# A change to a kernel

A Trainium2 kernel in Tile. Each change is traced through the code before it is run; then its result is given, and at the end why.

## The inputs

From the reference program:

~~~python
D_MODEL = 2048
BATCH = 1
SEQ = 256
DEPTH = 2
MEM_TOKENS = 256
EPS = 1e-6
ROPE_THETA = 10000.0
Q_BLOCK = 128
MLA_HEADS = D_MODEL // 256
QK_NOPE_DIM = 128
QK_ROPE_DIM = 64
QK_HEAD_DIM = QK_NOPE_DIM + QK_ROPE_DIM
V_HEAD_DIM = 128
Q_LORA_RANK = D_MODEL // 4
KV_LORA_RANK = D_MODEL // 8
MLA_WIDTH = MLA_HEADS * V_HEAD_DIM
CONV_WIDTH = D_MODEL // 4
CONV_K = 3
MEM_HEADS = 4
MEM_HEAD_DIM = D_MODEL // 16
MEM_WIDTH = MEM_HEADS * MEM_HEAD_DIM
MIX_WIDTH = MLA_WIDTH + CONV_WIDTH + MEM_WIDTH
IN_SPLITS = (Q_LORA_RANK, KV_LORA_RANK, QK_ROPE_DIM, CONV_WIDTH, CONV_WIDTH, CONV_WIDTH, MEM_WIDTH, MIX_WIDTH)
IN_COLS = Q_LORA_RANK + KV_LORA_RANK + QK_ROPE_DIM + 3 * CONV_WIDTH + MEM_WIDTH + MIX_WIDTH
DEPTH_2 = 1
GRID_W = 64
CTX_LEN = 256
N_MIXERS = 3
N_MOD = 6
MLP_HIDDEN = 4 * D_MODEL
NORM_EPS = 1e-6
FNET_GROUPS = 8
FNET_GROUP_DIM = D_MODEL // FNET_GROUPS
HGRN_EXPAND = 128
HGRN_HEADS = D_MODEL // HGRN_EXPAND
HGRN_DK = HGRN_EXPAND
HGRN_CHUNK = 16
def setup_inputs(seed=0):
    out = dict(first_inputs(seed))
    for name, value in second_inputs(seed + 1).items():
        if name != "x":
            out[name + "_2"] = value
    return out
def setup_inputs(seed=0):
    import zlib
    import numpy as np
    out = dict(_drawn_inputs(seed))
    spreads = {}
    factors = {'q_norm_g': 8.0, 'kv_norm_g': 8.0, 'mem_norm_g': 8.0, 'b_mod_2': 6.4, 'norm_g_2': 4.31}
    for name, (base, spread) in spreads.items():
        noise = np.random.default_rng([zlib.crc32(name.encode()), seed]).standard_normal(out[name].shape)
        drawn = base * np.exp(spread * noise) if base else spread * noise
        out[name] = __import__('jax').numpy.asarray(drawn.astype(out[name].dtype))
    for name, factor in factors.items():
        out[name] = (out[name] * factor).astype(out[name].dtype)
    return out
~~~

## The kernel

This version passes the check below.

~~~python
import math
from contextlib import ExitStack
import numpy as np
import concourse.bass as bass
import concourse.tile as tile
from concourse import mybir
from concourse.masks import make_identity
F32 = mybir.dt.float32
F32R = mybir.dt.float32r
I32 = mybir.dt.int32
AF = mybir.ActivationFunctionType
ALU = mybir.AluOpType
AX = mybir.AxisListType
P = 128
D = 2048
S = 256
KD = D // P
EPS = 1e-6
NH = 8
QD = 192
SLOTS = 23
COL_Q, COL_KV, COL_GB, COL_GC, COL_X, COL_QM, COL_G = 0, 512, 832, 1344, 1856, 2368, 2880
def inv_freq():
    f = np.float32
    return (f(1.0) / (f(10000.0) ** (np.arange(0, 64, 2, dtype=f) / f(64)))).astype(f).reshape(1, 32)
def half_turns():
    m = np.zeros((P, P), np.float32)
    for i in range(P):
        m[i + 32 if i % 64 < 32 else i - 32, i] = -1.0 if i % 64 < 32 else 1.0
    return m
def fourier_tables():
    i = np.arange(256)
    ang = 2.0 * np.pi * ((i[:, None] * i[None, :]) % 256) / 256.0
    c, s = np.cos(ang), np.sin(ang)
    a = np.concatenate([c[:, :128], s[:, :128]], axis=1)
    a[:, 128] = c[:, 128]
    return np.stack([a, c, s]).astype(np.float32)
def two_pi_parts():
    rest, parts = 2.0 * math.pi, []
    for _ in range(3):
        e = math.floor(math.log2(rest))
        q = 2.0 ** (e - 7)
        parts.append(math.floor(rest / q) * q)
        rest -= parts[-1]
    parts.append(rest)
    return parts
class Block:
    def __init__(self, tc, a, ctx):
        self.tc, self.nc, self.a = tc, tc.nc, a
        pool = lambda name, bufs, **k: ctx.enter_context(tc.tile_pool(name=name, bufs=bufs, **k))
        self.const = pool("const", 1)
        self.main = pool("main", SLOTS)
        self.wp = pool("wp", 1)
        self.tmp = pool("tmp", 1)
        self.ps = pool("ps", 4, space=bass.MemoryType.PSUM)
        self.n = 0
    def nm(self, s):
        self.n += 1
        return f"{s}_{self.n}"
    def slot(self, shape, dt=F32):
        return self.main.tile(shape, dt, tag="s4", name=self.nm("s4"))
    def t(self, tag, bufs, shape, dt=F32):
        return self.tmp.tile(shape, dt, tag=tag, name=self.nm(tag), bufs=bufs)
    def half(self, shape, dt=F32):
        return self.t("g2", 8, shape, dt)
    def t1(self, shape):
        return self.t("t1", 2, shape)
    def small(self, shape, dt=F32):
        return self.t("sm", 16, shape, dt)
    def acc(self):
        return self.ps.tile([P, 512], F32, tag="acc", name=self.nm("acc"), bufs=4)
    def hs(self):
        return self.ps.tile([P, 512], F32, tag="hs", name=self.nm("hs"), bufs=2)
    def tp(self):
        return self.ps.tile([P, 512], F32, tag="tp", name=self.nm("tp"), bufs=2)
    def spread(self):
        self.flip = not getattr(self, "flip", False)
        return self.tp() if self.flip else self.acc()
    def wsplit(self, src, heads=False):
        nc = self.nc
        shp = list(src.shape)
        n = int(np.prod(shp[1:]))
        raw = self.wp.tile([P, 1024], F32, tag="wr", name=self.nm("wr"), bufs=3)
        hi = self.wp.tile([P, 1024], F32R, tag="wh", name=self.nm("wh"), bufs=4)
        lo = self.wp.tile([P, 1024], F32R, tag="wl", name=self.nm("wl"), bufs=4)
        def view(t):
            t = t[:, :n]
            return t.rearrange("p (a b) -> p a b", a=shp[1])
        nc.sync.dma_start(view(raw), src)
        if heads:
            cut = lambda t, a, b: view(t)[:, :, a:b].rearrange("p k (h c) -> p k h c", h=2)
            full = view(raw).rearrange("p k (h c) -> p k h c", h=2)
            for a, b, part in ((0, 2 * P, full[:, :, :, 0:P]), (2 * P, 2 * QD, full[:, :, :, P:QD])):
                nc.scalar.copy(cut(hi, a, b), part)
                nc.vector.tensor_sub(cut(lo, a, b), part, cut(hi, a, b).bitcast(F32))
        else:
            nc.scalar.copy(hi[:, :n], raw[:, :n])
            nc.vector.tensor_sub(lo[:, :n], raw[:, :n], hi[:, :n].bitcast(F32))
        self.wmod_tick()
        return view(hi), view(lo)
    def mm_tok(self, o, tb, act, wh, wl, first, last):
        nc = self.nc
        xh, xl = (act[:, h, tb * P:(tb + 1) * P] for h in range(2))
        nc.tensor.matmul(o, xh, wh, start=first, stop=False)
        nc.tensor.matmul(o, xh, wl, start=False, stop=False)
        nc.tensor.matmul(o, xl, wh, start=False, stop=last)
    def gemm_tok(self, pairs, wsrc, n, evac):
        ps = [self.acc() for _ in range(2)]
        for i, at in enumerate(pairs):
            hi, lo = self.wsplit(wsrc(i))
            for k in range(2):
                for tb in range(2):
                    self.mm_tok(ps[tb][:, :n], tb, at[:, k], hi[:, k, :], lo[:, k, :], i + k == 0,
                                i == len(pairs) - 1 and k == 1)
        for tb in range(2):
            evac(tb, ps[tb][:, :n])
    def gemm_tok_quads(self, pairs, ks, w3, c0, evac, after=None):
        tiles, n = [], 2 * len(pairs)
        ps = [self.acc()[:, :256] for _ in range(2)]
        def step(tb, i):
            if i // 4 == len(tiles):
                base = min(ks[i // 2])
                tiles.append((base, self.wsplit(w3[:, base:base + 4, c0:c0 + 256])))
            base, (hi, lo) = tiles[i // 4]
            k = ks[i // 2][i % 2] - base
            self.mm_tok(ps[tb], tb, pairs[i // 2][:, i % 2], hi[:, k], lo[:, k], i == 0, i == n - 1)
        if after is None:
            for i in range(n):
                for tb in range(2):
                    step(tb, i)
            for tb in range(2):
                evac(tb, ps[tb])
        else:
            for tb in range(2):
                step(tb, 0)
            for tb in range(2):
                for i in range(1, n):
                    step(tb, i)
                evac(tb, ps[tb])
                after(tb)
    def mm_feat(self, ps, wh, wl, act, first, last):
        nc = self.nc
        def a():
            nc.tensor.matmul(ps, wh, act.rearrange("p h t -> p (h t)"), start=first, stop=last)
        def b():
            nc.tensor.matmul(ps[:, S:], wl, act[:, 0, :], start=False, stop=False)
        if last and not first:
            b()
            a()
        else:
            a()
            b()
    def fold(self, ps, dst=None):
        nc = self.nc
        t = self.t("tf", 3, [P, S])
        nc.scalar.copy(t, ps[:, S:])
        dst = t if dst is None else dst
        nc.vector.tensor_tensor(dst, ps[:, :S], t, op=ALU.add)
        return dst
    def gemm_feat(self, at, w3, c0, evac):
        ps = [self.acc() for _ in range(2)]
        nk = 2 * len(at)
        for i in range(nk // 4):
            hi, lo = self.wsplit(w3[:, 4 * i:4 * i + 4, c0:c0 + 256])
            for kk in range(4):
                k = 4 * i + kk
                for b in range(2):
                    self.mm_feat(ps[b], hi[:, kk, b * P:(b + 1) * P], lo[:, kk, b * P:(b + 1) * P],
                                 at[k // 2][:, k % 2], k == 0, k == nk - 1)
        for b in range(2):
            evac(b, ps[b])
    def rstd(self, ss, n):
        nc = self.nc
        w = ss.shape[-1]
        v = self.small([P, w])
        r = self.small([P, w])
        nc.vector.tensor_scalar(v, ss, 1.0 / n, EPS, op0=ALU.mult, op1=ALU.add)
        nc.gpsimd.tensor_tensor(r, v, self.mhalf[:, :w], op=ALU.pow)
        return r
    def square_sum(self, out, src):
        j = self.t("jk", 1, [P, 512], mybir.dt.bfloat16)
        self.nc.scalar.activation(j[:, :src.shape[-1]], src, AF.Square, accum_out=out)
    def sum_rstd(self, ss, n):
        s = self.small([P, 2])
        self.nc.vector.tensor_reduce(out=s, in_=ss, axis=AX.X, op=ALU.add)
        return self.rstd(s, n)
    def block_rstd(self, ss, n):
        s = self.small([P, 1])
        self.nc.vector.tensor_reduce(out=s, in_=ss, axis=AX.X, op=ALU.add)
        return self.rstd(s, n)
    def across(self, r):
        nc = self.nc
        ps = self.tp()
        for tb in range(2):
            dg = self.t1([P, P])
            nc.vector.tensor_scalar(dg, self.ident, r[:, tb:tb + 1], None, op0=ALU.mult)
            nc.tensor.matmul(ps[:, tb * P:(tb + 1) * P], self.ones, dg, start=True, stop=True)
        rb = self.t("rb", 1, [P, S])
        nc.scalar.copy(rb, ps[:, :S])
        return rb
    def split_into(self, dst, src):
        self.nc.scalar.copy(dst[0], src)
        self.nc.vector.tensor_sub(dst[1], src, dst[0].bitcast(F32))
    def transpose_scaled(self, cols, nk, g):
        nc = self.nc
        out = []
        for kp in range(nk // 2):
            ps = self.spread()
            for j in range(2):
                for tb in range(2):
                    o = j * S + tb * P
                    nc.tensor.transpose(ps[:, o:o + P], cols(tb, 2 * kp + j), self.ident)
            at = self.slot([P, 2, 2, S], F32R)
            for j in range(2):
                k = 2 * kp + j
                src = ps[:, j * S:(j + 1) * S]
                nc.scalar.activation(at[:, j, 0, :], src, AF.Copy, scale=g[:, k:k + 1])
                nc.vector.scalar_tensor_tensor(at[:, j, 1, :], in0=src, scalar=g[:, k:k + 1],
                                               in1=at[:, j, 0, :].bitcast(F32), op0=ALU.mult, op1=ALU.subtract)
            out.append(at)
        return out
    def transposed_block(self, x, tb, r, put):
        nc = self.nc
        for c in range(4):
            xs = self.half([P, 512])
            nc.scalar.activation(xs, x[:, tb, c * 512:(c + 1) * 512], AF.Copy, scale=r)
            ps = self.spread()
            for j in range(4):
                nc.tensor.transpose(ps[:, j * P:(j + 1) * P], xs[:, j * P:(j + 1) * P], self.ident)
            put(c, ps)
    def setup(self):
        nc, a, c = self.nc, self.a, self.const
        self.ident = c.tile([P, P], F32, name="ident")
        make_identity(nc, self.ident)
        self.ones = c.tile([P, P], F32, name="ones")
        nc.vector.memset(self.ones, 1.0)
        self.mhalf = c.tile([P, 2], F32, name="mhalf")
        nc.vector.memset(self.mhalf, -0.5)
        self.ones_r = c.tile([P, P], F32R, name="ones_r")
        nc.vector.tensor_copy(self.ones_r, self.ones)
        self.rot = c.tile([P, P], F32, name="rot")
        nc.scalar.dma_start(self.rot, a["rot"])
        self.col = {}
        def bring(items, name):
            n = sum(s.shape[0] for _, s in items)
            r = self.t1([P, P])
            at = 0
            for key, s in items:
                nc.scalar.dma_start(r[at:at + s.shape[0], :], s)
                at += s.shape[0]
            ps = self.tp()
            nc.tensor.transpose(ps[:, :n], r[:n, :], self.ident[:n, :n])
            t = c.tile([P, n], F32, name=name)
            nc.vector.tensor_copy(t, ps[:, :n])
            at = 0
            for key, s in items:
                self.col[key] = t[:, at:at + s.shape[0]]
                at += s.shape[0]
        self.bring = bring
    def rope(self):
        nc, a, c = self.nc, self.a, self.const
        pi = self.small([P, 2], I32)
        nc.scalar.dma_start(pi, a["positions"].rearrange("o (b p) -> p (o b)", p=P))
        fr = self.t1([P, 32])
        nc.scalar.dma_start(fr, a["inv_freq"].to_broadcast([P, 32]))
        pf = self.small([P, 2])
        nc.vector.tensor_copy(pf, pi)
        ang = self.t1([P, 2, 32])
        for tb in range(2):
            nc.vector.tensor_scalar(ang[:, tb], fr, pf[:, tb:tb + 1], None, op0=ALU.mult)
        magic = 1.5 * 2.0 ** 23
        parts = two_pi_parts()
        w = self.half([P, 4, 2, 32])
        big, near, turn, r = (w[:, i] for i in range(4))
        def nearest(dst, src, unit):
            nc.vector.tensor_scalar(dst, src, 1.0 / unit, magic, op0=ALU.mult, op1=ALU.add)
            nc.vector.tensor_scalar(dst, dst, magic, None, op0=ALU.subtract)
        def less(dst, k, unit, src):
            nc.vector.scalar_tensor_tensor(dst, in0=k, scalar=-unit, in1=src, op0=ALU.mult, op1=ALU.add)
        nearest(big, ang, 2.0 * math.pi * 8192)
        less(near, big, 8192 * parts[0], ang)
        for p in parts[1:]:
            less(near, big, 8192 * p, near)
        nearest(turn, near, 2.0 * math.pi)
        less(r, big, 8192 * parts[0], ang)
        less(r, turn, parts[0], r)
        for p in parts[1:]:
            less(r, big, 8192 * p, r)
            less(r, turn, p, r)
        lim = 3.1415925
        nc.vector.tensor_scalar(r, r, lim, -lim, op0=ALU.min, op1=ALU.max)
        nc.vector.scalar_tensor_tensor(near, in0=r, scalar=-1.0, in1=r, op0=ALU.mult, op1=ALU.max)
        nc.vector.tensor_scalar(near, near, -1.0, math.pi / 2, op0=ALU.mult, op1=ALU.add)
        rep = self.half([P, 2, 2, 4, 32])
        for f, src in ((0, near), (1, r)):
            nc.scalar.activation(rep[:, f, :, 0], src, AF.Sin)
            for i in range(1, 4):
                nc.vector.tensor_copy(rep[:, f, :, i], rep[:, f, :, 0])
        ps = self.tp()
        for f in range(2):
            for tb in range(2):
                nc.tensor.transpose(ps[:, (2 * f + tb) * P:(2 * f + tb + 1) * P],
                                    rep[:, f, tb].rearrange("p a b -> p (a b)"), self.ident)
        self.table = c.tile([P, 2, S], F32, name="table")
        nc.scalar.copy(self.table.rearrange("p a b -> p (a b)"), ps)
    def rotate(self, dst, z):
        nc = self.nc
        ps = self.tp()
        nc.tensor.matmul(ps[:, :S], self.rot, z, start=True, stop=True)
        t = self.t1([P, S])
        nc.vector.tensor_tensor(t, ps[:, :S], self.table[:, 1], op=ALU.mult)
        nc.vector.tensor_tensor(dst, z, self.table[:, 0], op=ALU.mult)
        nc.vector.tensor_tensor(dst, dst, t, op=ALU.add)
    def wmod_init(self):
        nc, a = self.nc, self.a
        t = self.small([P, KD])
        self.cs = self.const.tile([P, KD], F32, name="cs")
        nc.scalar.activation(t, self.col["c"], AF.Tanh, scale=0.5)
        nc.vector.tensor_scalar(self.cs, self.col["c"], 0.5, None, op0=ALU.mult)
        nc.vector.scalar_tensor_tensor(self.cs, in0=t, scalar=1.0, in1=self.cs, op0=ALU.add, op1=ALU.mult)
        self.wm3 = a["w_mod_2"][0].rearrange("(k p) n -> p k n", p=P)
        self.mod = {}
        self.rate = 0.0
        self.credit = 0.0
        self.wm_done = 0
        self.wm_gen = self.wmod_steps()
        for i in (0, 1, 3, 4):
            self.mod[i] = self.const.tile([P, KD], F32, name=f"mod{i}")
    def wmod_steps(self):
        nc, a = self.nc, self.a
        for i in (1, 0, 4, 3, 2, 5):
            if i in (2, 5):
                self.mod[i] = self.row_gain(a["norm_g_2"][0, 1:2] if i == 2 else a["norm_g_2"][0, 3:4])
            for h in range(2):
                c0 = i * D + h * 1024
                acc = self.wp.tile([P, 1024], F32, tag="wma", name=self.nm("wma"), bufs=1)
                for k in range(KD):
                    w = self.wp.tile([P, 1024], F32, tag="wmr", name=self.nm("wmr"), bufs=2)
                    nc.sync.dma_start(w, self.wm3[:, k, c0:c0 + 1024])
                    if k == 0:
                        nc.vector.tensor_scalar(acc, w, self.cs[:, 0:1], None, op0=ALU.mult)
                    else:
                        nc.vector.scalar_tensor_tensor(acc, in0=w, scalar=self.cs[:, k:k + 1], in1=acc,
                                                       op0=ALU.mult, op1=ALU.add)
                    if k < KD - 1:
                        yield
                if i in (2, 5):
                    b = self.wp.tile([P, 1024], F32, tag="wmr", name=self.nm("wmr"), bufs=2)
                    nc.sync.dma_start(b[0:1, :], a["b_mod_2"][:, c0:c0 + 1024])
                    nc.vector.tensor_tensor(acc[0:1, :], acc[0:1, :], b[0:1, :], op=ALU.add)
                    hi = self.wp.tile([P, 1024], F32R, tag="wh", name=self.nm("wh"), bufs=4)
                    lo = self.wp.tile([P, 1024], F32R, tag="wl", name=self.nm("wl"), bufs=4)
                    self.split_into((hi, lo), acc)
                    for j in range(2):
                        ps = self.tp()
                        nc.tensor.matmul(ps, self.ones_r, hi[:, j * 512:(j + 1) * 512], start=True, stop=False)
                        nc.tensor.matmul(ps, self.ones_r, lo[:, j * 512:(j + 1) * 512], start=False, stop=True)
                        g = self.mod[i][2 * h + j]
                        nc.vector.tensor_tensor(g, ps, g, op=ALU.mult)
                else:
                    ps = self.tp()
                    for j in range(8):
                        nc.tensor.matmul(ps[:, j:j + 1], acc[:, j * P:(j + 1) * P], self.ones[:, 0:1],
                                         start=True, stop=True)
                    bc = self.col["b0" if i < 2 else "b1"]
                    b0 = (i % 3) * KD + 8 * h
                    nc.vector.tensor_tensor(self.mod[i][:, 8 * h:8 * h + 8], ps[:, :8], bc[:, b0:b0 + 8], op=ALU.add)
                yield
    def wmod_tick(self):
        self.credit = min(self.credit + self.rate, 2.0)
        while self.credit >= 1.0 and self.wm_done < self.limit:
            self.credit -= 1.0
            self.wmod_until(self.wm_done + 1)
    def wmod_until(self, n):
        while self.wm_done < n:
            next(self.wm_gen, None)
            self.wm_done += 1
    def row_gain(self, row):
        ts = [self.slot([P, 1024]) for _ in range(2)]
        parts = [ts[c // 2][:, (c % 2) * 512:(c % 2 + 1) * 512] for c in range(4)]
        for c in range(4):
            self.nc.sync.dma_start(parts[c], row[:, c * 512:(c + 1) * 512].to_broadcast([P, 512]))
        return parts
    def project(self, x, pairs, w3, ks, gain, og=None, then=None, tail=None, before_last=None, hold=False):
        nc = self.nc
        fresh = og is None
        if fresh:
            og = [self.slot([P, 2, 512]) for _ in range(4)]
        ss, sx = self.small([P, 2, 5]), self.small([P, 2, 4])
        ready, done = [], [0]
        def evac(c, off, tb, ps):
            n = ps.shape[-1]
            o = og[c][:, tb, off:off + n]
            if not fresh:
                nc.vector.tensor_tensor(o, ps, o, op=ALU.add)
                ps = o
            i = c + (off > 0)
            self.square_sum(ss[:, tb, i:i + 1], ps)
            nc.vector.tensor_tensor(o, ps, gain[c][:, off:off + n], op=ALU.mult)
        def after(tb):
            r = self.block_rstd(ss[:, tb], D)
            for c in range(4):
                xc = x[:, tb, c * 512:(c + 1) * 512]
                nc.vector.scalar_tensor_tensor(xc, in0=og[c][:, tb, :], scalar=r, in1=xc, op0=ALU.mult, op1=ALU.add)
                if tail is None:
                    self.square_sum(sx[:, tb, c:c + 1], xc)
                else:
                    tail(tb, c, xc)
            if then is not None:
                ready.append(self.block_rstd(sx[:, tb], D))
                if tb == 1 or not hold:
                    while done[0] < len(ready):
                        then(done[0], ready[done[0]])
                        done[0] += 1
        for c in range(3):
            self.gemm_tok(pairs, lambda i: w3[:, ks[i][0]:ks[i][1] + 1:ks[i][1] - ks[i][0], c * 512:(c + 1) * 512],
                          512, lambda tb, ps: evac(c, 0, tb, ps))
        self.gemm_tok_quads(pairs, ks, w3, 1536, lambda tb, ps: evac(3, 0, tb, ps))
        if before_last is not None:
            before_last()
        self.gemm_tok_quads(pairs, ks, w3, 1792, lambda tb, ps: evac(3, 256, tb, ps), after)
    def head(self, qk, scale, v, evac):
        nc = self.nc
        sc = self.hs()
        for qb in range(2):
            o = sc[:, qb * S:(qb + 1) * S]
            for i, (q, k) in enumerate(qk):
                nc.tensor.matmul(o, q[:, qb * P:(qb + 1) * P], k, start=(i == 0), stop=(i == len(qk) - 1))
        m = self.small([P, 2])
        nc.vector.tensor_reduce(out=m, in_=sc.rearrange("p (a b) -> p a b", a=2), axis=AX.X, op=ALU.max)
        nc.vector.tensor_scalar(m, m, -scale, None, op0=ALU.mult)
        p = self.t("hp", 2, [P, 2, S])
        rs = self.small([P, 2])
        for qb in range(2):
            nc.scalar.activation(p[:, qb], sc[:, qb * S:(qb + 1) * S], AF.Exp, bias=m[:, qb:qb + 1], scale=scale,
                                 accum_out=rs[:, qb:qb + 1])
        nc.vector.reciprocal(rs, rs)
        for qb in range(2):
            nc.vector.tensor_scalar(p[:, qb], p[:, qb], rs[:, qb:qb + 1], None, op0=ALU.mult)
        ps = self.hs()
        for kc in range(2):
            for qb in range(2):
                o = kc * S + qb * P
                nc.tensor.transpose(ps[:, o:o + P], p[:, qb, kc * P:(kc + 1) * P], self.ident)
        pt = self.t("ht", 1, [P, 2, S])
        nc.scalar.copy(pt.rearrange("p a b -> p (a b)"), ps)
        out = self.hs()
        for kc in range(2):
            nc.tensor.matmul(out[:, :S], v(kc), pt[:, kc], start=(kc == 0), stop=(kc == 1))
        evac(out[:, :S])
    def gated(self, y, j, out, gate):
        nc = self.nc
        t = self.t("tg", 2, [P, S])
        nc.vector.scalar_tensor_tensor(t, in0=out, scalar=0.5, in1=gate, op0=ALU.mult, op1=ALU.mult)
        self.split_into((y[:, j, 0, :], y[:, j, 1, :]), t)
    def gate_group(self, at, w3, c0, dst):
        nc = self.nc
        def evac(b, ps):
            z = self.fold(ps, dst[:, b])
            th = self.t("tt", 1, [P, S])
            nc.scalar.activation(th, z, AF.Tanh, scale=0.5)
            nc.vector.scalar_tensor_tensor(z, in0=th, scalar=1.0, in1=z, op0=ALU.add, op1=ALU.mult)
        self.gemm_feat(at, w3, c0, evac)
    def memory_transposed(self, l):
        nc, a = self.nc, self.a
        mem = a["mem"][0].rearrange("(b p) n -> p b n", p=P)
        ss = self.small([P, 2, 4])
        at = []
        for c in range(4):
            mt = self.wp.tile([P, 1024], F32, tag="wr", name=self.nm("wr"), bufs=3)
            mt = mt.rearrange("p (b n) -> p b n", b=2)
            nc.sync.dma_start(mt, mem[:, :, c * 512:(c + 1) * 512])
            k0 = l * KD + 4 * c
            at += self.transpose_scaled(lambda tb, k: mt[:, tb, k * P:(k + 1) * P], 4, self.col["mem"][:, k0:k0 + 4])
            for tb in range(2):
                self.square_sum(ss[:, tb, c:c + 1], mt[:, tb, :])
        r = self.sum_rstd(ss, D)
        return at, r, self.across(r)
    def memory(self, l, at, r, rb):
        nc, a = self.nc, self.a
        mk = self.slot([P, 4, S])
        wk = a["w_mk"][l].rearrange("(k p) n -> p k n", p=P)
        wv = a["w_mv"][l].rearrange("(k p) n -> p k n", p=P)
        for g in range(2):
            def evac(b, ps):
                z = self.fold(ps, mk[:, 2 * g + b])
                nc.vector.tensor_tensor(z, z, rb, op=ALU.mult)
            self.gemm_feat(at, wk, g * 256, evac)
        mv = self.slot([P, 2, 512])
        self.gemm_tok(at, lambda i: wv[:, 2 * i:2 * i + 2, :], 512,
                      lambda tb, ps: nc.scalar.activation(mv[:, tb], ps, AF.Copy, scale=r[:, tb:tb + 1]))
        return mk, mv
    def layer_input(self, l, x):
        nc = self.nc
        at = []
        g = self.col["pre"][:, l * KD:(l + 1) * KD]
        def take(tb, r):
            if not at:
                at.extend(self.slot([P, 2, 2, S], F32R) for _ in range(8))
            e = slice(tb * P, (tb + 1) * P)
            def put(q, ps):
                for j in range(4):
                    k = 4 * q + j
                    hi, lo = (at[k // 2][:, k % 2, h, e] for h in range(2))
                    src = ps[:, j * P:(j + 1) * P]
                    nc.scalar.activation(hi, src, AF.Copy, scale=g[:, k:k + 1])
                    nc.vector.scalar_tensor_tensor(lo, in0=src, scalar=g[:, k:k + 1], in1=hi.bitcast(F32),
                                                   op0=ALU.mult, op1=ALU.subtract)
            self.transposed_block(x, tb, r, put)
        return at, take
    def layer(self, l, at, mk, mv):
        nc, a = self.nc, self.a
        wi = a["w_in"][l].rearrange("(k p) n -> p k n", p=P)
        def latent(c0, n, rank, key, nk):
            z = self.slot([P, 2, n])
            sq = self.small([P, 2])
            def evac(tb, ps):
                nc.scalar.copy(z[:, tb], ps)
                self.square_sum(sq[:, tb:tb + 1], z[:, tb, 0:rank])
            self.gemm_tok(at, lambda i: wi[:, 2 * i:2 * i + 2, c0:c0 + n], n, evac)
            rz = self.rstd(sq, rank)
            for tb in range(2):
                nc.scalar.activation(z[:, tb, 0:rank], z[:, tb, 0:rank], AF.Copy, scale=rz[:, tb:tb + 1])
            return z, lambda: self.transpose_scaled(lambda tb, k: z[:, tb, k * P:(k + 1) * P], nk,
                                                    self.col[key][:, nk * l:nk * l + nk])
        zq, make_ql = latent(COL_Q, 512, 512, "q", 4)
        zk, make_kl = latent(COL_KV, 320, 256, "kv", 2)
        qm = self.slot([P, 4, S])
        for g in range(2):
            self.gemm_feat(at, wi, COL_QM + g * 256, lambda b, ps: self.fold(ps, qm[:, 2 * g + b]))
        ql = make_ql()
        kl = make_kl()
        kd = self.t1([P, 2, 2, 64])
        for i in range(2):
            nc.gpsimd.tensor_copy(kd[:, :, i, :], zk[:, :, 256:320])
        ps = self.tp()
        for tb in range(2):
            nc.tensor.transpose(ps[:, tb * P:(tb + 1) * P], kd[:, tb].rearrange("p a b -> p (a b)"), self.ident)
        kz = self.t1([P, S])
        nc.scalar.copy(kz, ps[:, :S])
        kpe = self.t("kpe", 1, [P, S])
        self.rotate(kpe, kz)
        y = {}
        def mem_pair(g):
            gt = self.half([P, 2, S])
            self.gate_group(at, wi, COL_G + 1536 + g * 256, gt)
            y[6 + g] = self.slot([P, 2, 2, S], F32R)
            for j in range(2):
                h = 2 * g + j
                self.head([(qm[:, h], mk[:, h])], P ** -0.5, lambda kc: mv[:, kc, h * P:(h + 1) * P],
                          lambda out: self.gated(y[6 + g], j, out, gt[:, j]))
        wq = a["w_uq"][l].rearrange("(k p) n -> p k n", p=P)
        wkv = a["w_ukv"][l].rearrange("(k p) n -> p k n", p=P)
        def lift(g):
            qn, kn, vt = (self.half([P, 2, S]) for _ in range(3))
            qpe = self.t("qpe", 2, [P, S])
            ps = [self.acc() for _ in range(3)]
            for i in range(2):
                hi, lo = self.wsplit(wq[:, 2 * i:2 * i + 2, 2 * g * QD:(2 * g + 2) * QD], heads=True)
                for kk in range(2):
                    act, first, last = ql[i][:, kk], i + kk == 0, i + kk == 2
                    for j in range(3):
                        e = slice(j * P, (j + 1) * P)
                        self.mm_feat(ps[j], hi[:, kk, e], lo[:, kk, e], act, first, last)
            for j in range(2):
                self.fold(ps[j], qn[:, j])
            self.rotate(qpe, self.fold(ps[2]))
            ps = [self.acc() for _ in range(2)]
            pv = self.tp()
            hi, lo = (t.rearrange("p k (h c) -> p k h c", c=P)
                      for t in self.wsplit(wkv[:, :, g * 512:(g + 1) * 512]))
            for kk in range(2):
                for j in range(2):
                    self.mm_feat(ps[j], hi[:, kk, 2 * j], lo[:, kk, 2 * j], kl[0][:, kk], kk == 0, kk == 1)
            for tb in range(2):
                o = pv[:, tb * S:(tb + 1) * S].rearrange("p (a b) -> p a b", a=2)
                for kk in range(2):
                    xh, xl = (kl[0][:, kk, h, tb * P:(tb + 1) * P] for h in range(2))
                    wh, wl = hi[:, kk, 1::2], lo[:, kk, 1::2]
                    nc.tensor.matmul(o, xh, wh, start=(kk == 0), stop=False)
                    nc.tensor.matmul(o, xh, wl, start=False, stop=False)
                    nc.tensor.matmul(o, xl, wh, start=False, stop=(kk == 1))
            for j in range(2):
                self.fold(ps[j], kn[:, j])
            nc.scalar.copy(vt.rearrange("p a b -> p (a b)"), pv)
            return qn, qpe, kn, vt
        def main_pair(g, parts):
            qn, qpe, kn, vt = parts
            gt = self.half([P, 2, S])
            self.gate_group(at, wi, COL_G + g * 256, gt)
            y[g] = self.slot([P, 2, 2, S], F32R)
            for j in range(2):
                e = slice(64 * j, 64 * j + 64)
                self.head([(qn[:, j], kn[:, j]), (qpe[e], kpe[e])], QD ** -0.5,
                          lambda kc: vt[:, kc, j * P:(j + 1) * P],
                          lambda out: self.gated(y[g], j, out, gt[:, j]))
        cw = self.col["conv"][:, 12 * l:12 * l + 12]
        def conv_half(g):
            gz = self.half([P, 2, S])
            u = self.t("u", 1, [P, 2, S + 2])
            nc.gpsimd.memset(u[:, :, 0:1], 0.0)
            nc.gpsimd.memset(u[:, :, S + 1:S + 2], 0.0)
            self.gemm_feat(at, wi, COL_GC + g * 256, lambda b, ps: self.fold(ps, gz[:, b]))
            def evac_u(b, ps):
                t = self.fold(ps)
                nc.vector.tensor_tensor(u[:, b, 1:S + 1], t, gz[:, b], op=ALU.mult)
            self.gemm_feat(at, wi, COL_X + g * 256, evac_u)
            cv = self.half([P, 2, S])
            for b in range(2):
                w = lambda j: cw[:, 4 * j + 2 * g + b:4 * j + 2 * g + b + 1]
                nc.vector.tensor_scalar(cv[:, b], u[:, b, 0:S], w(0), None, op0=ALU.mult)
                for j in (1, 2):
                    nc.vector.scalar_tensor_tensor(cv[:, b], in0=u[:, b, j:j + S], scalar=w(j), in1=cv[:, b],
                                                   op0=ALU.mult, op1=ALU.add)
            def evac_b(b, ps):
                t = self.fold(ps)
                nc.vector.tensor_tensor(cv[:, b], cv[:, b], t, op=ALU.mult)
            self.gemm_feat(at, wi, COL_GB + g * 256, evac_b)
            gt = self.half([P, 2, S])
            self.gate_group(at, wi, COL_G + 1024 + g * 256, gt)
            y[4 + g] = self.slot([P, 2, 2, S], F32R)
            for b in range(2):
                self.gated(y[4 + g], b, cv[:, b], gt[:, b])
        mem_pair(0)
        lifted = lift(0)
        mem_pair(1)
        for g in range(4):
            main_pair(g, lifted)
            if g < 3:
                lifted = lift(g + 1)
        gain = self.row_gain(a["post_norm_g"][l:l + 1])
        conv_half(0)
        conv_half(1)
        order = (6, 7, 0, 1, 2, 3, 4, 5)
        return ([y[i] for i in order], a["w_o"][l].rearrange("(k p) n -> p k n", p=P),
                [(2 * i, 2 * i + 1) for i in order], gain)
    def fnet_prepare(self):
        nc = self.nc
        self.tables = []
        for i in range(3):
            raw = self.half([P, 2, 256])
            nc.sync.dma_start(raw, self.a["fourier"][i].rearrange("(b p) n -> p b n", p=P))
            if i == 0:
                self.tables.append(raw)
            else:
                t = self.slot([P, 2, 2, 256], F32R)
                self.split_into((t[:, :, 0, :], t[:, :, 1, :]), raw)
                self.tables.append(t)
        gs, sh = self.small([P, KD]), self.small([P, KD])
        nc.vector.tensor_scalar(gs, self.mod[1], 1.0, None, op0=ALU.add)
        nc.vector.tensor_tensor(gs, gs, self.col["n0"], op=ALU.mult)
        nc.vector.tensor_scalar(sh, self.mod[0], float(S), None, op0=ALU.mult)
        self.fscale = gs, sh
    def fnet_take(self, tb, r):
        t = self.tables[0][:, tb]
        self.nc.vector.tensor_scalar(t, t, r, None, op0=ALU.mult)
    def fnet(self, x):
        nc, a = self.nc, self.a
        ta, cg, sg = self.tables
        gs, sh = self.fscale
        pt = {}
        for gp in range(4):
            for nh in range(2):
                w = self.half([P, 2, 256])
                c = 4 * gp + nh
                for j in range(2):
                    k = c + 2 * j
                    ps = self.spread()[:, :256]
                    for tb in range(2):
                        nc.tensor.matmul(ps, x[:, tb, k * P:(k + 1) * P], ta[:, tb, :], start=(tb == 0), stop=(tb == 1))
                    nc.scalar.activation(w[:, j], ps, AF.Copy, scale=gs[:, k:k + 1])
                nc.vector.tensor_tensor(w[:, :, 0], w[:, :, 0], sh[:, c:c + 3:2], op=ALU.add)
                t = self.slot([P, 2, 2, 256], F32R)
                self.split_into((t[:, :, 0, :], t[:, :, 1, :]), w)
                pt[gp, nh] = t
        zt, ks = [], []
        for gp in range(4):
            for mh in range(2):
                ps, p1 = self.acc(), self.tp()
                m = slice(mh * P, (mh + 1) * P)
                def mm(o, tab, cols):
                    n = 0
                    for nh in range(2):
                        for ti, pi in ((0, 0), (0, 1), (1, 0)):
                            nc.tensor.matmul(o, tab[:, nh, ti, m], pt[gp, nh][:, :, pi, cols], start=(n == 0), stop=(n == 5))
                            n += 1
                mm(ps[:, 0:256].rearrange("p (a b) -> p a b", a=2), cg, slice(0, 128))
                mm(ps[:, 256:512].rearrange("p (a b) -> p a b", a=2), sg, slice(128, 256))
                mm(p1[:, 0:2].rearrange("p (a b) -> p a b", a=2), cg, slice(128, 129))
                u = ps[:, 0:256].rearrange("p (a b) -> p a b", a=2)
                v = self.t1([P, 2, 128])
                nc.scalar.copy(v.rearrange("p a b -> p (a b)"), ps[:, 256:512])
                nc.gpsimd.memset(v[:, :, 0:1], 0.0)
                z = self.half([P, 2, 256])
                nc.vector.tensor_tensor(z[:, :, 0:128], u, v, op=ALU.subtract)
                nc.vector.tensor_tensor(z[:, :, 255:128:-1], u[:, :, 1:128], v[:, :, 1:128], op=ALU.add)
                nc.vector.tensor_copy(z[:, :, 128], p1[:, 0:2])
                t = self.slot([P, 2, 2, S], F32R)
                self.split_into((t[:, :, 0, :], t[:, :, 1, :]), z)
                zt.append(t)
                ks.append((4 * gp + mh, 4 * gp + mh + 2))
        return zt, a["fnet_w_out_2"][0].rearrange("(k p) n -> p k n", p=P), ks, self.mod[2]
    def mlp_input(self, x):
        nc = self.nc
        at = []
        gs = self.small([P, KD])
        sh = self.mod[3]
        nc.vector.tensor_scalar(gs, self.mod[4], 1.0, None, op0=ALU.add)
        nc.vector.tensor_tensor(gs, gs, self.col["n2"], op=ALU.mult)
        def take(tb, r):
            if not at:
                at.extend(self.slot([P, 2, 2, S], F32R) for _ in range(8))
            e = slice(tb * P, (tb + 1) * P)
            def put(q, ps):
                h = self.half([P, 4, P])
                for j in range(4):
                    k = 4 * q + j
                    nc.vector.tensor_scalar(h[:, j], ps[:, j * P:(j + 1) * P], gs[:, k:k + 1], sh[:, k:k + 1],
                                            op0=ALU.mult, op1=ALU.add)
                for i in range(2):
                    t = at[2 * q + i]
                    self.split_into((t[:, :, 0, e], t[:, :, 1, e]), h[:, 2 * i:2 * i + 2])
            self.transposed_block(x, tb, r, put)
        return at, take
    def mlp(self, x, at, out):
        nc, a = self.nc, self.a
        w1 = a["w_mlp_in_2"][0].rearrange("(k p) n -> p k n", p=P)
        w2 = a["w_mlp_out_2"][0].rearrange("(k p) n -> p k n", p=P)
        hid, parts = {}, 8
        def rise(q):
            hid[q] = []
            for g in range(4):
                t = self.slot([P, 2, 2, S], F32R)
                hid[q].append(t)
                def evac(b, ps):
                    s = self.fold(ps)
                    nc.vector.scalar_tensor_tensor(s, in0=s, scalar=0.0, in1=s, op0=ALU.max, op1=ALU.mult)
                    self.split_into((t[:, b, 0, :], t[:, b, 1, :]), s)
                self.gemm_feat(at, w1, q * 1024 + g * 256, evac)
        og = []
        def fall(q):
            for c in range(4):
                if q == 0:
                    og.append(self.slot([P, 2, 512]))
                o = og[c]
                def evac(tb, ps):
                    if q == 0:
                        nc.scalar.copy(o[:, tb], ps)
                    else:
                        nc.vector.tensor_tensor(o[:, tb], ps, o[:, tb], op=ALU.add)
                self.gemm_tok(hid[q], lambda i: w2[:, 8 * q + 2 * i:8 * q + 2 * i + 2, c * 512:(c + 1) * 512], 512, evac)
        rise(0)
        for q in range(1, parts):
            rise(q)
            fall(q - 1)
        self.wmod_until(192)
        k0 = 8 * (parts - 1)
        self.project(x, hid[parts - 1], w2, [(k0 + 2 * i, k0 + 2 * i + 1) for i in range(4)], self.mod[5], og=og,
                     tail=lambda tb, c, xc: nc.sync.dma_start(out[tb * P:(tb + 1) * P, c * 512:(c + 1) * 512], xc))
    def run(self):
        nc, a = self.nc, self.a
        self.setup()
        ng = a["norm_g_2"]
        vec = lambda t: t.rearrange("l (k p) -> (l k) p", p=P)
        self.bring([("mem", vec(a["mem_norm_g"]))], "cols_m")
        self.rate, self.limit, self.credit = 0.0, 128, 0.0
        mem = self.memory_transposed(0)
        self.bring([("pre", vec(a["pre_norm_g"])), ("n0", vec(ng[0, 0:1])), ("n2", vec(ng[0, 2:3])),
                    ("c", vec(a["c_2"])), ("q", vec(a["q_norm_g"])), ("kv", vec(a["kv_norm_g"]))], "cols_a")
        b = a["b_mod_2"]
        self.bring([("conv", a["conv_w"].rearrange("l j (k p) -> (l j k) p", p=P)),
                    ("b0", vec(b[:, 0:2 * D])), ("b1", vec(b[:, 3 * D:5 * D]))], "cols_b")
        kv = self.memory(0, *mem)
        x = self.const.tile([P, 2, D], F32, name="x")
        sx = self.small([P, 2, 4])
        for c in range(4):
            nc.sync.dma_start(x[:, :, c * 512:(c + 1) * 512],
                              a["x"][0].rearrange("(b p) n -> p b n", p=P)[:, :, c * 512:(c + 1) * 512])
            for tb in range(2):
                self.square_sum(sx[:, tb, c:c + 1], x[:, tb, c * 512:(c + 1) * 512])
        at, take = self.layer_input(0, x)
        for tb in range(2):
            take(tb, self.block_rstd(sx[:, tb], D))
        self.rope()
        self.wmod_init()
        self.rate = 0.56
        args = self.layer(0, at, *kv)
        got = []
        at, take = self.layer_input(1, x)
        self.project(x, *args, then=take, hold=True, before_last=lambda: got.append(self.memory_transposed(1)))
        kv = self.memory(1, *got[0])
        args = self.layer(1, at, *kv)
        self.wmod_until(128)
        self.rate, self.limit = 1.0, 160
        self.fnet_prepare()
        self.project(x, *args, then=self.fnet_take)
        self.wmod_until(160)
        args = self.fnet(x)
        at, take = self.mlp_input(x)
        self.project(x, *args, then=take)
        self.rate, self.limit = 0.2, 192
        self.mlp(x, at, a["out"])
_INS = ["x", "mem", "positions", "pre_norm_g", "w_in", "q_norm_g", "w_uq", "kv_norm_g", "w_ukv", "conv_w",
        "mem_norm_g", "w_mk", "w_mv", "w_o", "post_norm_g", "c_2", "w_mod_2", "b_mod_2", "norm_g_2",
        "w_mlp_in_2", "w_mlp_out_2", "fnet_w_out_2"]
_CONSTS = [("inv_freq", inv_freq), ("fourier", fourier_tables), ("rot", half_turns)]
def kernel(**inputs):
    import concourse.bacc as bacc
    from concourse.bass_utils import run_bass_kernel_spmd
    nc = bacc.Bacc("TRN2", target_bir_lowering=False, num_devices=1)
    arrays, args = {}, {}
    given = [(n, np.ascontiguousarray(inputs[n])) for n in _INS]
    given += [(n, f()) for n, f in _CONSTS]
    for name, arr in given:
        arrays[f"in_{name}_dram"] = arr
        args[name] = nc.dram_tensor(f"in_{name}_dram", arr.shape, mybir.dt.from_np(arr.dtype),
                                    kind="ExternalInput").ap()
    out = nc.dram_tensor("out_0_dram", (1, S, D), F32, kind="ExternalOutput").ap()
    args["out"] = out[0]
    with tile.TileContext(nc) as tc, ExitStack() as ctx:
        Block(tc, args, ctx).run()
    r = run_bass_kernel_spmd(nc, [arrays], core_ids=[0])
    return r.results[0]["out_0_dram"]
~~~

## The check

Each version is built for the chip and then run in the instruction-level simulator with its race detector on. The run must end, and the outputs must be finite and agree with the reference within bounds. A version can fail by a data race, a semaphore race, a deadlock, NaN or inf, wrong values, a read of memory that it has not written, or a refusal by the build. The simulator fills memory that was never written with NaN and refuses most reads of bytes that still belong to an earlier tile. Tile gives a tile its slot at its first write; tiles of one tag take their slots in the order in which the code first writes them, while other ready work may be reordered; a deadlock over slots is found when the kernel is built.

## Change 1, to the kernel above

~~~diff
--- before.py
+++ after.py
@@ -169,14 +169,15 @@
                                  at[k // 2][:, k % 2], k == 0, k == nk - 1)
         for b in range(2):
             evac(b, ps[b])
+    def power(self, v):
+        w = v.shape[-1]
+        r = self.small([P, w])
+        self.nc.gpsimd.tensor_tensor(r, v, self.mhalf[:, :w], op=ALU.pow)
+        return r
     def rstd(self, ss, n):
-        nc = self.nc
-        w = ss.shape[-1]
-        v = self.small([P, w])
-        r = self.small([P, w])
-        nc.vector.tensor_scalar(v, ss, 1.0 / n, EPS, op0=ALU.mult, op1=ALU.add)
-        nc.gpsimd.tensor_tensor(r, v, self.mhalf[:, :w], op=ALU.pow)
-        return r
+        v = self.small([P, ss.shape[-1]])
+        self.nc.vector.tensor_scalar(v, ss, 1.0 / n, EPS, op0=ALU.mult, op1=ALU.add)
+        return self.power(v)
     def square_sum(self, out, src):
         j = self.t("jk", 1, [P, 512], mybir.dt.bfloat16)
         self.nc.scalar.activation(j[:, :src.shape[-1]], src, AF.Square, accum_out=out)
@@ -185,9 +186,9 @@
         self.nc.vector.tensor_reduce(out=s, in_=ss, axis=AX.X, op=ALU.add)
         return self.rstd(s, n)
     def block_rstd(self, ss, n):
-        s = self.small([P, 1])
-        self.nc.vector.tensor_reduce(out=s, in_=ss, axis=AX.X, op=ALU.add)
-        return self.rstd(s, n)
+        v, j = self.small([P, 1]), self.small([P, ss.shape[-1]])
+        self.nc.vector.tensor_scalar(j, ss, 1.0 / n, EPS, op0=ALU.mult, op1=ALU.add, accum_out=v)
+        return self.power(v)
     def across(self, r):
         nc = self.nc
         ps = self.tp()
@@ -381,13 +382,12 @@
         for c in range(4):
             self.nc.sync.dma_start(parts[c], row[:, c * 512:(c + 1) * 512].to_broadcast([P, 512]))
         return parts
-    def project(self, x, pairs, w3, ks, gain, og=None, then=None, tail=None, before_last=None, hold=False):
+    def project(self, x, pairs, w3, ks, gain, og=None, then=None, tail=None, before_last=None, late=True):
         nc = self.nc
         fresh = og is None
         if fresh:
             og = [self.slot([P, 2, 512]) for _ in range(4)]
         ss, sx = self.small([P, 2, 5]), self.small([P, 2, 4])
-        ready, done = [], [0]
         def evac(c, off, tb, ps):
             n = ps.shape[-1]
             o = og[c][:, tb, off:off + n]
@@ -407,18 +407,23 @@
                 else:
                     tail(tb, c, xc)
             if then is not None:
-                ready.append(self.block_rstd(sx[:, tb], D))
-                if tb == 1 or not hold:
-                    while done[0] < len(ready):
-                        then(done[0], ready[done[0]])
-                        done[0] += 1
-        for c in range(3):
+                then(tb, self.block_rstd(sx[:, tb], D))
+        def group(c):
             self.gemm_tok(pairs, lambda i: w3[:, ks[i][0]:ks[i][1] + 1:ks[i][1] - ks[i][0], c * 512:(c + 1) * 512],
                           512, lambda tb, ps: evac(c, 0, tb, ps))
-        self.gemm_tok_quads(pairs, ks, w3, 1536, lambda tb, ps: evac(3, 0, tb, ps))
+        for c in range(3):
+            group(c)
         if before_last is not None:
             before_last()
-        self.gemm_tok_quads(pairs, ks, w3, 1792, lambda tb, ps: evac(3, 256, tb, ps), after)
+        rate, self.rate = self.rate, 0.0
+        if late:
+            self.gemm_tok_quads(pairs, ks, w3, 1536, lambda tb, ps: evac(3, 0, tb, ps))
+            self.gemm_tok_quads(pairs, ks, w3, 1792, lambda tb, ps: evac(3, 256, tb, ps), after)
+        else:
+            group(3)
+            for tb in range(2):
+                after(tb)
+        self.rate = rate
     def head(self, qk, scale, v, evac):
         nc = self.nc
         sc = self.hs()
@@ -476,7 +481,7 @@
                 self.square_sum(ss[:, tb, c:c + 1], mt[:, tb, :])
         r = self.sum_rstd(ss, D)
         return at, r, self.across(r)
-    def memory(self, l, at, r, rb):
+    def memory(self, l, at, r, rb, between=None):
         nc, a = self.nc, self.a
         mk = self.slot([P, 4, S])
         wk = a["w_mk"][l].rearrange("(k p) n -> p k n", p=P)
@@ -486,6 +491,8 @@
                 z = self.fold(ps, mk[:, 2 * g + b])
                 nc.vector.tensor_tensor(z, z, rb, op=ALU.mult)
             self.gemm_feat(at, wk, g * 256, evac)
+        if between is not None:
+            between()
         mv = self.slot([P, 2, 512])
         self.gemm_tok(at, lambda i: wv[:, 2 * i:2 * i + 2, :], 512,
                       lambda tb, ps: nc.scalar.activation(mv[:, tb], ps, AF.Copy, scale=r[:, tb:tb + 1]))
@@ -676,7 +683,7 @@
         zt, ks = [], []
         for gp in range(4):
             for mh in range(2):
-                ps, p1 = self.acc(), self.tp()
+                pu, pv = self.acc(), self.tp()
                 m = slice(mh * P, (mh + 1) * P)
                 def mm(o, tab, cols):
                     n = 0
@@ -684,17 +691,16 @@
                         for ti, pi in ((0, 0), (0, 1), (1, 0)):
                             nc.tensor.matmul(o, tab[:, nh, ti, m], pt[gp, nh][:, :, pi, cols], start=(n == 0), stop=(n == 5))
                             n += 1
-                mm(ps[:, 0:256].rearrange("p (a b) -> p a b", a=2), cg, slice(0, 128))
-                mm(ps[:, 256:512].rearrange("p (a b) -> p a b", a=2), sg, slice(128, 256))
-                mm(p1[:, 0:2].rearrange("p (a b) -> p a b", a=2), cg, slice(128, 129))
-                u = ps[:, 0:256].rearrange("p (a b) -> p a b", a=2)
+                u = pu[:, 0:260].rearrange("p (a b) -> p a b", a=2)
+                mm(u, cg, slice(0, 130))
+                mm(pv[:, 0:256].rearrange("p (a b) -> p a b", a=2), sg, slice(128, 256))
                 v = self.t1([P, 2, 128])
-                nc.scalar.copy(v.rearrange("p a b -> p (a b)"), ps[:, 256:512])
+                nc.scalar.copy(v.rearrange("p a b -> p (a b)"), pv[:, 0:256])
                 nc.gpsimd.memset(v[:, :, 0:1], 0.0)
                 z = self.half([P, 2, 256])
-                nc.vector.tensor_tensor(z[:, :, 0:128], u, v, op=ALU.subtract)
+                nc.vector.tensor_tensor(z[:, :, 0:128], u[:, :, 0:128], v, op=ALU.subtract)
                 nc.vector.tensor_tensor(z[:, :, 255:128:-1], u[:, :, 1:128], v[:, :, 1:128], op=ALU.add)
-                nc.vector.tensor_copy(z[:, :, 128], p1[:, 0:2])
+                nc.vector.tensor_copy(z[:, :, 128], u[:, :, 128])
                 t = self.slot([P, 2, 2, S], F32R)
                 self.split_into((t[:, :, 0, :], t[:, :, 1, :]), z)
                 zt.append(t)
@@ -770,31 +776,31 @@
         b = a["b_mod_2"]
         self.bring([("conv", a["conv_w"].rearrange("l j (k p) -> (l j k) p", p=P)),
                     ("b0", vec(b[:, 0:2 * D])), ("b1", vec(b[:, 3 * D:5 * D]))], "cols_b")
-        kv = self.memory(0, *mem)
         x = self.const.tile([P, 2, D], F32, name="x")
         sx = self.small([P, 2, 4])
-        for c in range(4):
-            nc.sync.dma_start(x[:, :, c * 512:(c + 1) * 512],
-                              a["x"][0].rearrange("(b p) n -> p b n", p=P)[:, :, c * 512:(c + 1) * 512])
+        at, take = self.layer_input(0, x)
+        def first():
+            for c in range(4):
+                nc.sync.dma_start(x[:, :, c * 512:(c + 1) * 512],
+                                  a["x"][0].rearrange("(b p) n -> p b n", p=P)[:, :, c * 512:(c + 1) * 512])
+                for tb in range(2):
+                    self.square_sum(sx[:, tb, c:c + 1], x[:, tb, c * 512:(c + 1) * 512])
             for tb in range(2):
-                self.square_sum(sx[:, tb, c:c + 1], x[:, tb, c * 512:(c + 1) * 512])
-        at, take = self.layer_input(0, x)
-        for tb in range(2):
-            take(tb, self.block_rstd(sx[:, tb], D))
+                take(tb, self.block_rstd(sx[:, tb], D))
+        kv = self.memory(0, *mem, between=first)
         self.rope()
         self.wmod_init()
-        self.rate = 0.56
+        self.rate, self.limit = 0.66, 160
         args = self.layer(0, at, *kv)
-        got = []
+        got, rs = [], []
         at, take = self.layer_input(1, x)
-        self.project(x, *args, then=take, hold=True, before_last=lambda: got.append(self.memory_transposed(1)))
-        kv = self.memory(1, *got[0])
+        self.project(x, *args, then=lambda tb, r: rs.append(r), late=False,
+                     before_last=lambda: got.append(self.memory_transposed(1)))
+        kv = self.memory(1, *got[0], between=lambda: [take(tb, rs[tb]) for tb in range(2)])
         args = self.layer(1, at, *kv)
         self.wmod_until(128)
-        self.rate, self.limit = 1.0, 160
         self.fnet_prepare()
-        self.project(x, *args, then=self.fnet_take)
-        self.wmod_until(160)
+        self.project(x, *args, then=self.fnet_take, before_last=lambda: self.wmod_until(160))
         args = self.fnet(x)
         at, take = self.mlp_input(x)
         self.project(x, *args, then=take)
~~~

### Trace

1. The hunks, in diff order.
 - `rstd` is split; `power` holds the `gpsimd` pow (tag `sm`).
 - `block_rstd` now does scaling, EPS and sum in one `tensor_scalar` with `accum_out=v`, plus a scratch tile `j` (tag `sm`).
 - `project` loses `hold`, `ready` and `done`, gains `late`, `group(c)` and a zeroed `self.rate` for the last columns (`og`, `ss`, `sx`, tags `acc`, `wh`, `wl`).
 - `memory` gains `between`, called before `mv`.
 - `fnet` puts column 128 into the `u` product: `pu` holds 260 columns, `pv` (tag `tp`) the sine product.
 - `run` moves the x load into `between=first`, sets rate 0.66 and limit 160 from layer 0, calls the first `project` with `late=False`, and defers `take` through `rs`.

2. `power` and `rstd`. `rstd` writes `v` with `tensor_scalar`, then `power(v)` uses `self.mhalf[:, :w]`. `mhalf` is [P, 2], and every `v` has w of 1 or 2. All operands lie in SBUF, which GpSimd may access. Same arithmetic; closed.

3. `block_rstd` arithmetic. Does `accum_out` with `op1=ALU.add` give the mean square? If each element gets EPS and the results are summed, the total is sum/n plus 4 or 5 times 1e-6. If EPS seeds the sum instead, it is sum/n plus 1e-6. Against mean squares of ordinary size the difference is far below a visible error. `j` has the input's width and is never read. What the instruction reads is the whole of `ss`, so every column of that argument must have been written; the callers are taken up in step 6.

4. `project` with `late=True` (the second and third calls). Columns 0 to 2 go through `group`, with `off` 0. Then the quads at 1536 call `evac(3, 0, tb, ps)` and those at 1792 call `evac(3, 256, tb, ps)`. With `i = c + (off > 0)` the indices are 0, 1, 2, 3, 4, so all five columns of `ss[:, tb]` are written before `after(tb)`.
 Can a wmod step take a `wh` tile while the last quads hold four? `rate, self.rate = self.rate, 0.0` stops credit from growing. A credit of 1 or more can remain only once `wm_done` has reached `limit`, and then the loop condition blocks. Closed.

5. `project` with `late=False` (the first call). `group(3)` runs `gemm_tok` with n=512 over columns 1536 to 2047, two `acc` tiles of one bank each, eight weight tiles of 2 x 512 = 1024 columns, which fit. `evac(3, 0, tb, ps)` writes `og[3][:, tb, 0:512]` and uses `gain[3][:, 0:512]`. Both shapes agree. `after(0)` and `after(1)` follow.

6. Which columns of `ss` does that path write? The tile is still `ss, sx = self.small([P, 2, 5]), self.small([P, 2, 4])`. By hand:
 - c=0, off=0: i=0.
 - c=1: i=1.
 - c=2: i=2.
 - c=3, off=0: i = 3 + 0 = 3.
 No call has `off` 256, so `ss[:, 0, 4:5]` and `ss[:, 1, 4:5]` get no `square_sum`. Is there a memset, a narrower slice or another writer? `evac` holds the only write to `ss`. `after` still says `r = self.block_rstd(ss[:, tb], D)`, and the new body passes all of `ss`, five wide, into `tensor_scalar`. The fifth fp32 of each row, bytes 16 to 19 for tb=0 and 36 to 39 for tb=1, is therefore read without this tile ever having written it. The `sm` slots are recycled: well over 16 `sm` tiles have been first-written by then (setup norms, rope, wmod and layer 0's latents), so those bytes belong to an earlier tile or were never filled. A read in the first project call cannot avoid them on any schedule.

7. `sx` in the same call: `self.square_sum(sx[:, tb, c:c + 1], xc)` for c=0..3 covers all four columns because `tail` is None. Sound.

8. `rs` lifetimes. After `rs[0]` is written, `after(1)` writes six more `sm` tiles, and `memory(1)` writes none before `between`. With 16 slots both survive until `take`. The memory `r` is read by the `mv` evacuation before layer 1's latents recycle that far. Closed.

9. wmod advance. One layer has 92 `wsplit` calls, the ticking part of a project 24, memory 16. At 0.66 the count is about 60 after layer 0, 76 after the first project, 87 after `memory(1)`; it passes 128 near the 64th `wsplit` of layer 1, inside `conv_half(0)`. There `row_gain` takes two `main` slots: `at` 8, `y` 6, `gain` 2, plus 2 make 18, rising to 20 with the last two `y`, under 23. In the second project: `y` 8, `gain` 2, `mod[2]` 2, tables 2, `og` 4, also 18. The row epilogue's extra `wh` and `wl` fall in `gemm_feat`, which needs only the current pair of four. Closed.

10. `between=first` and the deferred `take`. `x` is loaded before `square_sum` and `take` read it, and `layer_input(0, x)` only builds closures. In the first memory, `at` of eight plus `mk`, `at` 8 and `mv` make 18 slots. `self.rate` is 0.0 there, so `wmod_tick` does not reach the generator that `wmod_init` makes later. Closed.

11. `fnet`. `pu[:, 0:260]` seen as 2 x 130 matches `slice(0, 130)` of `pt`, whose rows are 256 wide; 260 fp32 is 1040 bytes, inside one 2 KiB bank. Column 129 is computed and never used. `pv` is a separate bank, so the two groups, each started by its own `start=(n == 0)`, do not clear each other's written-bits; the Trainium skill's PSUM page states that a first matmul clears the whole bank. `u[:, :, 128]` is the column-128 product that `p1` held. VectorE takes one PSUM input per instruction. Sound.

12. Weighing. The slot counts, the written-bits, the wmod schedule and the moved loads all close. The one open fault is step 6: with `late=False`, `evac` never writes column 4 of `ss`, yet `block_rstd(ss[:, tb], D)` reads it. It is met at the first `after(0)`, on every schedule, before any output. If the read were let through, NaN or a foreign value would enter `r`. The forecast is a refused read of bytes this tile has not written.

Verdict before the run: it reads memory that it has not written, or goes out of bounds (chance of passing: 3 in 100).

### Result

The version read memory that it had not written, or went out of bounds.

~~~text
RuntimeError: Attempt to read data for sbuf tensor sm_798_3756 (id: 683) accessed memory that's potentially conflicting with
  - sm_149_779 (line 63, 
~~~

## Trying a fix

Step 6 found it. The refused tile `sm_798_3756` is likely its five-column `ss`, and `sm_149_779` an earlier tile of tag `sm`; the message is cut. With `late=False` only four columns are written, so here the tile is given four. `sx` is sound.

~~~diff
--- before.py
+++ after.py
@@ -388,5 +388,5 @@
         if fresh:
             og = [self.slot([P, 2, 512]) for _ in range(4)]
-        ss, sx = self.small([P, 2, 5]), self.small([P, 2, 4])
+        ss, sx = self.small([P, 2, 5 if late else 4]), self.small([P, 2, 4])
         def evac(c, off, tb, ps):
             n = ps.shape[-1]
~~~

With `late=False` the indices 0 to 3 now fill `ss`, so `block_rstd` reads only written columns; the late calls keep five. No tile is added. What remains is a fault that the refused read hid: the deferred `take` or `accum_out`. The slot counts leave room (at most 22 of 23 in `main`), and the six `sm` tiles of `after(1)` leave `rs[0]` alone, so a pass is likely. Chance of passing: 88 in 100.

The patched version passed the check.

The run confirms that a four-column `ss` with `late=False` ends the refused read, and that the rest of the change passes beside it; the patched version was not run on a chip. The patch cures the fault and gives up nothing of the change. Passing `block_rstd` a slice of only the written columns in `after` would also do. No hunk was tested alone.

## Why change 1 failed

The rule that decides the case is the check's own: most reads of bytes that still belong to an earlier tile are refused, this one among them, and a tile owns only the bytes that it has written. In the kernel before the change every `project` ran the quads at 1792 with `off` 256, which wrote column 4.

On a chip too (not run), by the code, `accum_out` would add a stale value to the sum behind `r`, which scales the layer's output.

The trace in hindsight. No step's conclusion is overturned by the runs, but two steps contain a slip. Step 4 gives the `late=True` calls as the second and third; the call in `mlp` is a fourth, and it also writes all five columns. Step 9 places the row epilogue in `gemm_feat`. That holds for wmod step 144, but at 0.66 step 160 comes at the 19th `wsplit` of the second project, inside `gemm_tok`, which likewise needs only the current pair. Step 6 decided it, and its indices and byte offsets recount correctly. Step 9's counts also hold: 92, 24 and 16 `wsplit` calls, and the 129th wmod step near the 64th call of layer 1.

Step 3 left open where `accum_out` applies EPS. The patched version keeps that `block_rstd` and passes, so what the simulator does with EPS stays within the check's bounds; the run does not tell which of the two readings it is. It also keeps the new `fnet` columns, the deferred `take` and the rate of 0.66, so together they pass in the simulator. The trace named no second fault, and the run showed none.

To carry over. When a change alters which parts of a tile a path writes, as a branch that merges two column groups does, recount what that path writes and compare it with what each later instruction reads.
